# A change to a kernel

A Trainium2 kernel in raw Bass. Each change is traced through the code before it is run; then its result is given, and at the end why.

## The inputs

From the reference program:

~~~python
D_MODEL = 1024
BATCH = 1
SEQ = 512
DEPTH = 2
HEAD_DIM = 64
A_GROUPS = ((128, 1), (512, 4), (2048, 16))
A_HEADS_PER_GROUP = 4
A_N_GROUPS = len(A_GROUPS)
A_WIDTH = A_N_GROUPS * A_HEADS_PER_GROUP * HEAD_DIM
A_OUT = A_HEADS_PER_GROUP * HEAD_DIM
BLK = 128
B_CHUNK = 128
B_GROUPS = 4
B_WIDTH = 512
B_GROUP_DIM = B_WIDTH // B_GROUPS
C_WINDOWS = (2, 4, 8, 16)
C_GROUPS = len(C_WINDOWS)
C_WIDTH = 512
C_GROUP_DIM = C_WIDTH // C_GROUPS
N_BRANCH = 3
D_FF = 2816
EPS = 1e-6
Q_OFF = 0
K_OFF = Q_OFF + A_WIDTH
V_OFF = K_OFF + A_WIDTH
UB_OFF = V_OFF + A_WIDTH
VB_OFF = UB_OFF + B_WIDTH
C_OFF = VB_OFF + B_WIDTH
G_OFF = C_OFF + C_WIDTH
IN_WIDTH = G_OFF + N_BRANCH * D_MODEL
kernel_name = "hybrid_dilated_gmlp_pool_macaron"
_drawn_inputs = setup_inputs
def setup_inputs(seed: int = 0) -> dict:
    key = jax.random.key(seed)
    ks = jax.random.split(key, 32)
    f32 = jnp.float32
    nrm = lambda k, shape, fan_in: jax.random.normal(k, shape, f32) * (fan_in ** -0.5)
    gain = lambda k, shape: 1.0 + 0.05 * jax.random.normal(k, shape, f32)
    small = lambda k, shape: 0.01 * jax.random.normal(k, shape, f32)
    L = DEPTH
    return {
        "x": jax.random.normal(ks[0], (BATCH, SEQ, D_MODEL), f32),
        "ffn1_norm": gain(ks[1], (L, D_MODEL)),
        "ffn1_w_gate": nrm(ks[2], (L, D_MODEL, D_FF), D_MODEL),
        "ffn1_w_up": nrm(ks[3], (L, D_MODEL, D_FF), D_MODEL),
        "ffn1_w_down": nrm(ks[4], (L, D_FF, D_MODEL), D_FF),
        "mix_norm": gain(ks[5], (L, D_MODEL)),
        "w_in": nrm(ks[6], (L, D_MODEL, IN_WIDTH), D_MODEL),
        "b_gate": small(ks[7], (L, N_BRANCH * D_MODEL)),
        "b_ln_g": gain(ks[8], (L, B_WIDTH)),
        "b_ln_b": small(ks[9], (L, B_WIDTH)),
        "b_w_s": nrm(ks[10], (L, B_GROUPS, B_CHUNK, B_CHUNK), B_CHUNK),
        "b_b_s": gain(ks[11], (L, B_GROUPS, B_CHUNK)),
        "c_w": nrm(ks[12], (L, C_GROUPS, C_GROUP_DIM, C_GROUP_DIM), C_GROUP_DIM),
        "c_scale": gain(ks[13], (L, C_GROUPS, C_GROUP_DIM)),
        "w_proj_a": nrm(ks[14], (L, A_OUT, D_MODEL), A_OUT),
        "w_proj_b": nrm(ks[15], (L, B_WIDTH, D_MODEL), B_WIDTH),
        "w_proj_c": nrm(ks[16], (L, C_WIDTH, D_MODEL), C_WIDTH),
        "w_out": nrm(ks[17], (L, D_MODEL, D_MODEL), D_MODEL),
        "ffn2_norm": gain(ks[18], (L, D_MODEL)),
        "ffn2_w_gate": nrm(ks[19], (L, D_MODEL, D_FF), D_MODEL),
        "ffn2_w_up": nrm(ks[20], (L, D_MODEL, D_FF), D_MODEL),
        "ffn2_w_down": nrm(ks[21], (L, D_FF, D_MODEL), D_FF),
        "final_norm": gain(ks[22], (D_MODEL,)),
    }
def setup_inputs(seed=0):
    import zlib
    import numpy as np
    out = dict(_drawn_inputs(seed))
    spreads = {}
    factors = {'b_gate': 8.0,
     'b_ln_g': 4.196,
     'b_ln_b': 31.628,
     'b_b_s': 2.793,
     'c_scale': 2.969,
     'ffn2_norm': 3.483}
    for name, (base, spread) in spreads.items():
        noise = np.random.default_rng([zlib.crc32(name.encode()), seed]).standard_normal(out[name].shape)
        drawn = base * np.exp(spread * noise) if base else spread * noise
        out[name] = __import__('jax').numpy.asarray(drawn.astype(out[name].dtype))
    for name, factor in factors.items():
        out[name] = (out[name] * factor).astype(out[name].dtype)
    return out
~~~

## The kernel

This version passes the check below. Parts that the changes do not touch are left out, as marked.

~~~python
from contextlib import ExitStack, contextmanager
import concourse.bass as bass
from concourse import mybir
F32 = mybir.dt.float32
F32R = mybir.dt.float32r
BF16 = mybir.dt.bfloat16
I32 = mybir.dt.int32
ALU = mybir.AluOpType
ACT = mybir.ActivationFunctionType
P = 128
EPS = 1e-6
HEAD_DIM = 64
# ... lines 13 to 20 left out
UNIT_K = 8
UNIT_N = 256
class Count:
    def __init__(self, start=0):
        self.base, self.local, self.outer = start, 0, []
# ... lines 26 to 32 left out
        self.base, self.local = self.base + self.local + i * per, 0
    def leave(self, rounds, per):
        base, local = self.outer.pop()
        self.base, self.local = base, local + rounds * per
# ... lines 37 to 46 left out
def trunk(nc, x, ffn1_norm, ffn1_w_gate, ffn1_w_up, ffn1_w_down, mix_norm, w_in, b_gate, b_ln_g,
          b_ln_b, b_w_s, b_b_s, c_w, c_scale, w_proj_a, w_proj_b, w_proj_c, w_out, ffn2_norm,
          ffn2_w_gate, ffn2_w_up, ffn2_w_down, final_norm, out):
    DEPTH, D, FF = ffn1_w_gate.shape
    S = x.shape[1]
    KD = D // P
    KF = FF // P
    FF_UNITS = FF // UNIT_N
    D_PAIRS = D // UNIT_N
    TILES = S // P
    A_OUT = HEADS * HEAD_DIM
    A_WIDTH = GROUPS * A_OUT
    BW = b_ln_g.shape[1]
    KA, KB = A_OUT // P, BW // P
    Q_OFF, K_OFF, V_OFF = 0, A_WIDTH, 2 * A_WIDTH
    UB_OFF = 3 * A_WIDTH
    VB_OFF, C_OFF, G_OFF = UB_OFF + BW, UB_OFF + 2 * BW, UB_OFF + 3 * BW
    ATT = HEADS * RES
# ... lines 65 to 74 stand in the diff
    T1_, T3_, T2_, T4_, B11_, B21_, B22_ = (i * Q for i in range(7))
    A11_, A12_, A22_, S1_, S2_, S3_, S4_ = range(7)
    HI_ORDER = (A11_, A12_, A22_, S1_, S3_, S2_, S4_)
    assert (S, D, TILES, RES, KD) == (4 * P, 8 * P, 4, 4, 8) and len(DOWN_K) == 3
    assert FF % UNIT_N == 0 and D_PAIRS == 4 and BW == 2 * UNIT_N == S
    with ExitStack() as ctx:
        base = 16512
        def at(name, offset, cols, dt=F32):
            return nc.alloc_sbuf_tensor_at(name, [P, cols], dt, offset=base + offset)
        KB_ = 1024
# ... lines 85 to 87 left out
        raw = [at(f"raw{s}", (48 + 8 * s) * KB_, UNIT_K * UNIT_N) for s in range(2)]
        w_hi = [at(f"w_hi{s}", (64 + 16 * s) * KB_, UNIT_K * UNIT_N, F32R) for s in range(2)]
        w_lo = [at(f"w_lo{s}", (72 + 16 * s) * KB_, UNIT_K * UNIT_N, F32R) for s in range(2)]
# ... lines 91 to 93 left out
        gs, us = wide[:, S:3 * S], wide[:, 3 * S:5 * S]
# ... lines 95 to 99 left out
        M = 118 * KB_
        act_hi = at("act_hi", M, UNIT_K * S, F32R)
        act_lo = at("act_lo", M + 16 * KB_, UNIT_K * S, F32R)
# ... lines 103 to 105 left out
        raw7 = at("raw7", 16 * KB_, UNIT_K * UNIT_N)
        hi_d = at("hi_d", 32 * KB_, UNIT_K * UNIT_N, F32R)
        raw7_lo = at("raw7_lo", 16 * KB_, UNIT_K * UNIT_N, F32R)
        raw_lo = [at(f"raw_lo{s}", (48 + 8 * s) * KB_, UNIT_K * UNIT_N, F32R) for s in range(2)]
# ... lines 110 to 132 left out
        vT = [at("vT0", M + 20 * KB_, 2 * S), at("vT1", M + 36 * KB_, 2 * S), us]
# ... lines 134 to 192 left out
        side_evacuated = [sem(f"side_evacuated{s}") for s in range(2)]
# ... lines 194 to 203 left out
        act_hi_made = sem("act_hi_made")
        act_ready = sem("act_ready")
        w_sT_made = sem("w_sT_made")
# ... lines 207 to 237 left out
        s_ready = sem("s_ready")
# ... lines 239 to 241 left out
        TURNS_AT = (38, 76, 114, 152, 185, 217, 249, 281)
        MASK_STEPS = 1 + P // RES + (RES - 1) + 3 * RES
        OUT_DVE = ((0, 0, D // 2), (0, D // 2, D), (2, 0, D), (3, 0, D // 2))
        OUT_ACT = ((1, 0, D // 2), (1, D // 2, D), (3, D // 2, D))
        SUMS_AT = D - P
        OUT_BANKS = (0, 2, 0, 1)
        def index7(n):
            return n - PART_AT[1 if n < PART_AT[2] else 2]
        def buffers7(n, s0):
# ... lines 251 to 260 stand in the diff
            return t[:, at_col:at_col + Q].rearrange("p (k n) -> p k n", n=P)
        def pair(t, d, n=2 * S):
            return t[:, bass.ds(d * (2 * S), n)]
        @block.sync
        def _(sp):
            counts = dict(split_made=Count())
            def first_quarters():
                counts["split_made"].next()
                for q in range(D_PAIRS):
# ... lines 270 to 273 left out
            for vec in (ffn1_norm, final_norm, mix_norm, ffn2_norm, b_gate, c_scale):
                if len(vec.shape) == 1:
                    src = vec.rearrange("(k p) -> k p", p=P)
                elif len(vec.shape) == 2:
# ... lines 278 to 284 left out
            def load(parts):
                slot = load.slot
                sp.wait_ge(split_made, counts["split_made"].next())
                n = sum(src.shape[2] for src in parts)
                dst = raw[slot][:, 0:UNIT_K * n].rearrange("p (k n) -> p k n", n=n)
                for c, src in reversed(list(enumerate(parts))):
                    w = src.shape[2]
                    sp.dma_start(dst[:, 0:src.shape[1], c * w:(c + 1) * w], src).then_inc(raw_loaded[slot], 16)
                load.slot = 1 - slot
            load.slot = 0
# ... lines 295 to 297 left out
            def load7(src, i):
                dst = load7.dst[i % 3]
                sp.dma_start(dst[:, 0:src.shape[1] * UNIT_N].rearrange("p (k n) -> p k n", n=UNIT_N), src).then_inc(loaded7[i % 3], 16)
            def load_ffn(layer, w_gate, w_up, w_down, opened):
                s0 = 1 - load.slot if opened else load.slot
                g0 = counts["split_made"].now() - opened
                load7.dst = (raw7, raw[1 - s0], raw[s0])
                def split_of(n):
# ... lines 306 to 315 stand in the diff
                        if n < opened:
                            continue
                        src = view((w_gate, w_up)[j % 2], layer, (p0 + j // 2) * UNIT_N, UNIT_N)
                        if b == 0:
                            load([src])
                        else:
                            free7[n][0](free7[n][1])
                            load7(src, index7(n))
                            counts["split_made"].next()
                            load.slot = 1 - load.slot
                    k0, k1 = DOWN_K[b]
                    for d in range(D_PAIRS):
                        n = PART_AT[b] + 2 * (p1 - p0) + d
                        src = view(w_down, layer, d * UNIT_N, UNIT_N, k0, k1)
                        if b == 0:
                            load([src])
                            continue
                        free7[n][0](free7[n][1])
                        counts["split_made"].next()
# ... lines 335 to 341 stand in the diff
            load.slot = 1
            for layer in range(DEPTH):
                load_ffn(layer, ffn1_w_gate, ffn1_w_up, ffn1_w_down, 1)
                for off in (C_OFF, UB_OFF, VB_OFF):
                    for u in range(2):
                        load([view(w_in, layer, off + u * UNIT_N, UNIT_N)])
                for u in range(GROUPS):
                    load([view(w_in, layer, V_OFF + u * UNIT_N, UNIT_N)])
                for jp in range(2):
                    for a in QK_UNITS:
                        views = [view(w_in, layer, (Q_OFF if c < GROUPS else K_OFF) + (c % GROUPS) * A_OUT + jp * P, P)
                                 for c in a]
                        if jp == 0 and a == QK_UNITS[2]:
                            load(views[0:1])
                            load(views[1:2])
                        else:
                            load(views)
                def load_merge(col):
                    for g in range(3):
                        load([view(w_in, layer, G_OFF + g * D + col, UNIT_N)])
                    for w in (w_proj_b, w_proj_a, w_proj_c):
                        load([view(w, layer, col, UNIT_N)])
# ... lines 364 to 366 left out
                with rounds(sp, D_PAIRS // 2, counts, split_made=2) as half:
                    for d in range(2):
                        load([view(w_out, layer, half * (2 * UNIT_N) + d * UNIT_N, UNIT_N)])
                load_ffn(layer, ffn2_w_gate, ffn2_w_up, ffn2_w_down, 0)
                if layer < DEPTH - 1:
                    load([view(ffn1_w_gate, layer + 1, 0, UNIT_N)])
# ... lines 373 to 377 left out
        def _(pool):
# ... lines 379 to 399 left out
            for r in range(RES):
                m0 = masks[:, r * KEYS:r * KEYS + S]
                for sign, base_ in ((1, r), (-1, WINDOW0 - r)):
                    nc.gpsimd.affine_select(out=m0, in_=m0, compare_op=ALU.is_ge, fill=MASKED, base=base_,
                                            pattern=[[-sign, RES], [-RES * sign, P]],
                                            channel_multiplier=RES * sign).then_inc(mask_step, 1)
                    n += 1
                    pool.wait_ge(mask_step, n)
                m1 = masks[:, r * KEYS + S:r * KEYS + S + P]
                nc.gpsimd.affine_select(out=m1, in_=m1, compare_op=ALU.is_ge, fill=MASKED, base=0,
                                        pattern=[[-1, P]], channel_multiplier=1).then_inc(mask_step, 1)
# ... lines 411 to 417 stand in the diff
        def _(pe):
            counts = {k: Count() for k in ("ev0", "ev1", "sv0", "sv1", "h", "acc", "act", "w_sT", "pooled",
                                           "vb", "p", "pT", "head", "y", "merged", "unit7", "s")}
            counts["unit"] = Count(2)
            pe_slot = [0]
            def begin(s):
                pe.wait_ge(evacuated[s], counts[f"ev{s}"].next())
                return psum[s]
            def begin_side(s):
                pe.wait_ge(side_evacuated[s], counts[f"sv{s}"].next())
                return side[s]
            def unit():
                pe.wait_ge(split_made, counts["unit"].next())
                slot = pe_slot[0]
                pe_slot[0] = 1 - slot
                return w_hi[slot], w_lo[slot]
            def columns(dst, w, x_hi, x_lo, ks, first, last, x_k0=0, need=None, pause=None, halves=False):
                whi, wlo = w
# ... lines 436 to 438 left out
                for at, (c, k) in enumerate(order):
# ... lines 440 to 445 left out
                    for n, (l, r) in enumerate(((whi, x_hi), (whi, x_lo), (wlo, x_hi))):
# ... lines 447 to 452 left out
            def one_column(o, w):
                whi, wlo = w
                for k in range(KD):
                    for n, (l, r) in enumerate(((whi, h_hi), (whi, h_lo), (wlo, h_hi))):
# ... lines 457 to 484 left out
            def unit7(n, s0):
                s = n % 2
                o, o2 = begin(s), begin_side(s)
                _, w_lo_, _, t, hi = buffers7(n, s0)
# ... lines 489 to 507 left out
            def ffn():
                s0 = 1 - pe_slot[0]
# ... lines 510 to 512 left out
                for n in range(2, 2 * PART_PAIRS[0][1]):
                    columns(begin(n % 2), unit(), h_hi, h_lo, range(KD), True, True).then_inc(unit_done, 1)
                for b, (p0, p1) in enumerate(PART_PAIRS):
                    if b == 1:
                        pe.wait_ge(s_ready, counts["s"].next())
                    if b > 0:
                        for n in range(PART_AT[b], PART_AT[b] + 2 * (p1 - p0)):
                            unit7(n, s0)
                    def need_act(k):
                        if k % 2 == 0:
                            pe.wait_ge(act_ready, counts["act"].next())
                    for d in range(D_PAIRS):
# ... lines 525 to 531 stand in the diff
            pe.wait_ge(consts_made, 3)
            def turn_in(d, o):
                pe.wait_ge(x_loaded[d], 16)
                for c in range(2):
                    for t in range(TILES):
                        a = d * (2 * S) + t * UNIT_N + c * P
                        mm = nc.tensor.transpose(o[:, c * S + t * P:c * S + (t + 1) * P], x_in[:, a:a + P], ident[:, :])
                mm.then_inc(turned, 1)
            turn_in(0, begin_side(0))
# ... lines 541 to 545 left out
            for q in range(D_PAIRS):
# ... lines 547 to 551 left out
                else:
                    whi, wlo = unit()
                for c in range(2):
                    for k in (2 * q, 2 * q + 1):
# ... lines 556 to 558 left out
                        for n, (l, r) in enumerate(((w_hi[0], h_hi), (w_hi[0], h_lo), (w_lo[0], h_hi))):
# ... lines 560 to 564 left out
            for layer in range(DEPTH):
# ... lines 566 to 589 left out
                def rows(s, n):
                    o = begin(s)
                    whi, wlo = unit()
                    for t in range(TILES):
                        d = o[:, t * UNIT_N:t * UNIT_N + n]
                        for k in range(KD):
                            b = slice(k * n, (k + 1) * n)
                            for m, (l, r) in enumerate(((h_hi, whi), (h_lo, whi), (h_hi, wlo))):
# ... lines 598 to 639 left out
                def project_to(end):
                    for q in range(stream["at"], end):
# ... lines 642 to 647 left out
                        whi, wlo = stream["w"]
                        l, r = ((whi, h_hi), (whi, h_lo), (wlo, h_hi))[n]
# ... lines 650 to 669 left out
                def turn_pair(n):
                    pe.wait_ge(p_made, counts["p"].next())
                    if n == 0:
                        pe.wait_ge(side_evacuated[1], counts["sv1"].now(1))
# ... lines 674 to 681 left out
                def value_pair(n):
                    jp, r = divmod(n, RES)
                    pe.wait_ge(pT_made, counts["pT"].next())
                    pe.wait_ge(side_evacuated[0], counts["sv0"].now(1 if n == PAIRS - 1 else 0))
# ... lines 686 to 743 left out
        def _(act):
# ... lines 745 to 747 left out
            slot = [0]
            def split(k=UNIT_K, n=UNIT_N, parts=1):
                s = slot[0]
                slot[0] = 1 - s
                act.wait_ge(raw_loaded[s], counts[f"raw{s}"].next(16 * parts))
                act.wait_ge(unit_done, counts["unit"].now(2))
                nc.scalar.activation(w_hi[s][:, 0:k * n], raw[s][:, 0:k * n], ACT.Copy).then_inc(hi_made, 1)
            def taken(s):
                if s < 2:
                    act.wait_ge(evacuated[s], counts[f"ev{s}"].next())
                else:
                    act.wait_ge(side_evacuated[s - 2], counts[f"se{s - 2}"].next())
            def input_hi(gain, d):
                for c in range(2):
                    a = bass.ds(d * (2 * S) + c * S, S)
                    mm = nc.scalar.activation(h_hi[:, a], xT[:, a], ACT.Copy,
                                              scale=table[:, bass.ds(gain + 2 * d + c, 1)])
                mm.then_inc(h_hi_made, 1)
            def square(d, sq):
                nc.scalar.activation(sq[:, :], pair(xT, d), ACT.Square).then_inc(sq_made, 1)
            def residual(gain, d, s):
                taken(s)
                square(d, us)
                input_hi(gain, d)
            def last_residual(d, s):
                if d == D_PAIRS - 1:
                    act.wait_ge(x_half, 1)
                    nc.scalar.activation(us[:, 0:S], xT[:, 2 * d * S:(2 * d + 1) * S], ACT.Square).then_inc(sq_made, 1)
                    taken(s)
                    nc.scalar.activation(us[:, S:2 * S], xT[:, (2 * d + 1) * S:(2 * d + 2) * S], ACT.Square).then_inc(sq_made, 1)
                else:
                    taken(s)
                    square(d, us)
            def root(cols=None):
                counts["sd0"].next()
                act.wait_ge(side_evacuated[0], counts["se0"].next())
# ... lines 784 to 786 left out
            def step(k=UNIT_K, n=UNIT_N, parts=1):
                split(k, n, parts)
                counts["unit"].next()
            widths = [k1 - k0 for k0, k1 in DOWN_K]
            def ffn(layer, gain, last):
                g0 = counts["unit"].now()
                s0 = 1 - slot[0] if last else slot[0]
                def sums_hi(made, which):
                    act.wait_ge(s_made, counts["s"].now(made))
                    for q in which:
                        a = slice(q * KH * HALF, (q + 1) * KH * HALF)
# ... lines 798 to 809 stand in the diff
                    act.wait_ge(evacuated[0], counts["ev0"].next())
                    silu()
# ... lines 812 to 826 stand in the diff
                    nc.scalar.activation(dst, src, ACT.Copy).then_inc(hi_made, 1)
                def hi_b1(n):
                    w_raw, w_lo_, t, t_lo, w = buffers7(n, s0)
                    i = index7(n) % 3
                    act.wait_ge(loaded7[i], counts[f"l{i}"].next(16))
                    hi(w[:, B11_:B11_ + 2 * Q].rearrange("p (h k n) -> p h k n", h=2, n=P), blocks(w_raw)[:, :, :, 0, :])
                def hi_t123(n):
                    w_raw, w_lo_, t, t_lo, w = buffers7(n, s0)
                    act.wait_ge(t_made, counts["t"].next())
                    hi(w[:, 0:3 * Q], t[:, 0:3 * Q])
                def hi_rest(n):
                    w_raw, w_lo_, t, t_lo, w = buffers7(n, s0)
                    act.wait_ge(t_made, counts["t"].next())
                    hi(w[:, T4_:T4_ + Q], t[:, T4_:T4_ + Q])
                    hi(tile7(w, B22_), blocks(w_raw)[:, 1, :, 1, :])
                def up_hi(i):
# ... lines 843 to 851 stand in the diff
                    else:
                        act.wait_ge(raw_loaded[r], counts[f"raw{r}"].next(16))
                    act.wait_ge(unit_done, counts["unit"].now(2))
                    a = slice(0, k * UNIT_N)
                    hi(w[:, a], (raw7 if d == 1 else raw[r])[:, a])
                for i in range(PART_PAIRS[0][1]):
                    inner(i)
                    inner_hi(i)
                for b, (p0, p1) in enumerate(PART_PAIRS):
                    n0, k = PART_AT[b], 2 * (p1 - p0)
                    if b > 0:
                        for n in range(n0, n0 + k):
                            m = counts["unit7"].now()
                            counts["unit7"].next()
                            if n == n0:
                                done(n - 1)
                                hi_b1(n + 1)
                                hi_t123(n + 1)
                            elif n % 2:
                                counts["ev0"].next()
# ... lines 872 to 878 stand in the diff
                                if n > n0:
# ... lines 880 to 898 stand in the diff
                            hi_rest(n0 + k + D_PAIRS)
                        elif not last or layer < DEPTH - 1:
                            split()
                        counts["unit"].next()
                        if not final:
                            counts[f"ev{d % 2}"].next()
                        elif last and layer == DEPTH - 1:
                            last_residual(d, d % 2)
# ... lines 907 to 909 left out
                if last:
                    if layer < DEPTH - 1:
                        split()
# ... lines 913 to 916 left out
            nc.scalar.activation(table[:, 0:GAINS], psum[0][:, 0:GAINS], ACT.Copy).then_inc(table_made, 1)
            act.wait_ge(table_made, 1)
            X_IN = (side[0], side[1], psum[1], side[0])
            def first_input(d, c):
                if c == 0:
                    act.wait_ge(turned, d + 1)
                nc.scalar.activation(h_hi[:, (2 * d + c) * S:(2 * d + c + 1) * S], X_IN[d][:, c * S:(c + 1) * S], ACT.Copy,
                                     scale=table[:, T_FFN1 + 2 * d + c:T_FFN1 + 2 * d + c + 1]).then_inc(first_h_hi, 1)
            def first_weights(q):
                a = slice(q * 2 * UNIT_N, (q + 1) * 2 * UNIT_N)
                act.wait_ge(first_loaded[q], 16)
                nc.scalar.activation(w_hi[0][:, a], raw[0][:, a], ACT.Copy).then_inc(first_hi, 1)
            def keep(d, taken_):
                act.wait_ge(first_h, 2 * d + 2)
                nc.scalar.activation(pair(xT, d), X_IN[d][:, :], ACT.Copy).then_inc(taken_, 1)
# ... lines 932 to 943 left out
            keep(1, side_evacuated[1])
            keep(2, evacuated[1])
            slot[0] = 1
            split()
            keep(3, side_evacuated[0])
# ... lines 949 to 952 left out
            nc.scalar.activation(table[:, GAINS:N_VEC], side[1][:, GAINS:N_VEC], ACT.Copy).then_inc(side_evacuated[1], 1)
            act.wait_ge(side_evacuated[1], counts["se1"].next())
            for layer in range(DEPTH):
# ... lines 956 to 967 left out
                nc.scalar.activation(w_sT[:, :], side[1][:, 0:KB * P], ACT.Copy).then_inc(side_evacuated[1], 1)
                step()
                counts["ev1"].next()
                def pool_hi(s):
# ... lines 972 to 974 left out
                    for c in range(2):
                        g = 2 * s + c
                        mm = nc.scalar.activation(yc_hi[:, g * S:(g + 1) * S], side[s][:, c * S:(c + 1) * S], ACT.Copy,
                                                  scale=table[:, bass.ds(T_CSCALE + layer * KB + g, 1)])
                    mm.then_inc(yc_hi_made, 1)
                for u in range(2):
                    step()
                    act.wait_ge(evacuated[u], counts[f"ev{u}"].next())
                    nc.scalar.activation(pair(ub, u), pair(ub, u), ACT.Gelu).then_inc(gelu_made, 1)
# ... lines 984 to 994 left out
                def gating_hi(s):
                    act.wait_ge(yb_made, counts["yb"].next())
                    nc.scalar.activation(pair(yb_hi, s), gs[:, :], ACT.Copy).then_inc(yb_hi_made, 1)
                act.wait_ge(ln_var_made, counts["ln"].next())
                nc.scalar.activation(ln_rs, ln_rs, ACT.Sqrt).then_inc(ln_std_made, 1)
                def take_values(u):
                    s = V_SIDES[u]
                    act.wait_ge(side_done[s], counts[f"sd{s}"].next())
                    nc.scalar.activation(
                        v[:, :].rearrange("p (r n) -> p r n", r=RES)[:, :, u * UNIT_N:(u + 1) * UNIT_N],
                        side[s][:, :].rearrange("p (r n) -> p r n", r=RES), ACT.Copy).then_inc(side_evacuated[s], 1)
# ... lines 1006 to 1027 left out
                def head_hi(n):
# ... lines 1029 to 1031 left out
                    nc.scalar.activation(dst, side[1][:, KEYS:KEYS + P], ACT.Copy).then_inc(ya_hi_made, 1)
# ... lines 1033 to 1042 left out
                def take_turned():
                    act.wait_ge(pT_written, counts["pT_written"].next())
                    nc.scalar.activation(pT[0][:, :], side[1][:, 0:KEYS], ACT.Copy).then_inc(pT_made, 1)
                    act.wait_ge(pT_written, counts["pT_written"].next())
                    nc.scalar.activation(pT[1][:, :], side[0][:, 0:KEYS], ACT.Copy).then_inc(side_evacuated[0], 1)
# ... lines 1048 to 1071 left out
                def project(d, col):
# ... lines 1073 to 1079 left out
                    nc.scalar.activation(pair(m_hi, d), gate[0][:, :], ACT.Copy).then_inc(merged_hi_made, 1)
                project(0, bias_col)
                with rounds(act, D_PAIRS - 1, counts, unit=6, raw0=48, raw1=48, ev0=3, ev1=3, merged=1) as i:
                    col = bias_col + i * 2 + 2
                    for g in range(3):
                        step(KB if g == 2 else UNIT_K)
# ... lines 1086 to 1095 left out
            for n, (t, c0, c1) in enumerate(OUT_ACT):
                act.wait_ge(turned, D_PAIRS + t + 1)
                nc.scalar.activation(x_out[:, t * D + c0:t * D + c1], (side + psum)[t][:, c0:c1], ACT.Copy,
# ... lines 1099 to 1102 left out
        def _(dve):
            counts = {k: Count() for k in ("unit", "hi", "step", "h_hi", "sq", "acc", "side0", "side1", "std", "rstd",
                                           "silu", "act_hi", "gelu", "ln_std", "yc_hi", "yb_hi", "exp",
# ... lines 1106 to 1108 left out
            slot = [0]
            def side_out(s, ins):
                ins.then_inc(side_evacuated[s], 1)
# ... lines 1112 to 1115 left out
            def split(k=UNIT_K, n=UNIT_N):
                s = slot[0]
                slot[0] = 1 - s
                dve.wait_ge(hi_made, counts["hi"].next())
                a = slice(0, k * n)
                nc.vector.tensor_tensor(w_lo[s][:, a], raw[s][:, a], w_hi[s][:, a].bitcast(F32),
                                        ALU.subtract).then_inc(split_made, 1)
            def step(k=UNIT_K, n=UNIT_N):
                split(k, n)
                done()
            def done():
# ... lines 1127 to 1135 left out
            def residual(scale, gain, d, s):
                take(scale, d, s)
                add_squares(us)
                input_lo(gain, d)
            def last_residual(scale, d, s):
                if d == D_PAIRS - 1:
                    for c in range(2):
                        if c == 0:
                            dve.wait_ge(last_half_done, DEPTH * 2 * D_PAIRS)
                        else:
                            done()
# ... lines 1147 to 1151 left out
                    for c in range(2):
                        dve.wait_ge(sq_made, counts["sq"].next())
                        dve.wait_ge(acc_ready, counts["acc"].now())
                        nc.vector.tensor_tensor(acc[:, :], acc[:, :], us[:, c * S:(c + 1) * S], ALU.add).then_inc(acc_ready, 1)
                        counts["acc"].next()
                else:
                    take(scale, d, s)
                    add_squares(us)
# ... lines 1160 to 1163 left out
            def take(scale, d, s):
                x_, src = pair(xT, d), (psum + side)[s][:, :]
# ... lines 1166 to 1172 left out
                else:
                    v_ = side_out(s - 2, i_)
                    dve.wait_ge(side_evacuated[s - 2], v_)
# ... lines 1176 to 1201 left out
            def ffn(layer, own, gain, last):
                g0 = counts["unit"].now()
                s0 = 1 - slot[0] if last else slot[0]
# ... lines 1205 to 1220 left out
                def sums_lo(which):
                    for q in which:
                        dve.wait_ge(s_hi_made, counts["s_hi"].next())
                        a = slice(q * KH * HALF, (q + 1) * KH * HALF)
                        i_ = nc.vector.tensor_tensor(s_lo[:, a], s_sum[:, a], s_hi[:, a].bitcast(F32), ALU.subtract)
                    return i_
                def while_up(i):
                    if i == 1:
                        normalise_input(range(KH))
# ... lines 1230 to 1237 stand in the diff
                        dve.wait_ge(s_made, layer * 6 + (3 if last else 0) + 1)
# ... lines 1239 to 1249 stand in the diff
                    if not (first and not last):
                        split()
                    if first:
                        split()
                        inverse_root(False)
# ... lines 1255 to 1261 stand in the diff
                    dve.wait_ge(evacuated[1], v_)
                    dve.wait_ge(silu_made, counts["silu"].next())
                    nc.vector.tensor_tensor(us[:, :], us[:, :], gs[:, :], ALU.mult).then_inc(act_made, 1)
                    act_lo_part(i)
                    behind_pair(i)
                def t_sums(n):
                    w_raw, w_lo_, t, t_lo, w = buffers7(n, s0)
                    i = index7(n) % 3
                    dve.wait_ge(loaded7[i], counts[f"l{i}"].next(16))
# ... lines 1271 to 1278 left out
                def lo_first(n):
                    w_raw, w_lo_, t, t_lo, w = buffers7(n, s0)
                    dve.wait_ge(hi_made, counts["hi"].next())
                    nc.vector.tensor_tensor(blocks(w_lo_)[:, :, :, 0, :], blocks(w_raw)[:, :, :, 0, :], w[:, B11_:B11_ + 2 * Q].bitcast(F32)
                                            .rearrange("p (h k n) -> p h k n", h=2, n=P), ALU.subtract).then_inc(part_made, 1)
                    dve.wait_ge(hi_made, counts["hi"].next())
                    nc.vector.tensor_tensor(t_lo[:, 0:3 * Q], t[:, 0:3 * Q], w[:, 0:3 * Q].bitcast(F32),
                                            ALU.subtract).then_inc(part_made, 1)
                def lo_rest(n):
                    w_raw, w_lo_, t, t_lo, w = buffers7(n, s0)
                    dve.wait_ge(hi_made, counts["hi"].next())
                    nc.vector.tensor_tensor(t_lo[:, T4_:T4_ + Q], t[:, T4_:T4_ + Q], w[:, T4_:T4_ + Q].bitcast(F32),
# ... lines 1291 to 1298 stand in the diff
                    nc.vector.tensor_tensor(lo[:, a], (raw7 if d == 1 else raw[r])[:, a], w[:, a].bitcast(F32),
                                            ALU.subtract).then_inc(split_made, 1)
                    if d == 1:
                        counts["l0"].next(16)
                def two_halves(t):
                    return t.rearrange("p (h t) -> p h t", h=2)
                def twice(t):
                    return t.unsqueeze(1).broadcast_to([P, 2, HALF])
                def unit7(b, n, n0, k, pending):
                    s = n % 2
                    m = counts["unit7"].now()
                    counts["unit7"].next()
                    dst = us if s else gs
# ... lines 1312 to 1318 stand in the diff
                                                  two_halves(psum[s][:, 0:S]), twice(p1_copy), ALU.add))
                    if n < n0 + k - 1:
                        lo_rest(n + 1)
                    dve.wait_ge(product_done, 6 * m + 5)
                    chain(nc.vector.tensor_tensor(two_halves(u34[:, :]), two_halves(psum[s][:, S:2 * S]), twice(u2), ALU.add))
                    evac(s, nc.vector.tensor_tensor(dst[:, 3 * HALF:], psum[s][:, 3 * HALF:], u34[:, 0:HALF], ALU.add))
                    if pending is not None:
                        act_lo_part(pending)
                    if n < n0 + k - 2:
                        t_sums(n + 2)
                    done()
                    v_ = side_out(s, nc.vector.tensor_tensor(dst[:, HALF:3 * HALF], side[s][:, 0:S], u34[:, :], ALU.add))
                    if s == 1:
                        dve.wait_ge(side_evacuated[1], v_)
                        dve.wait_ge(silu_made, counts["silu"].next())
                        nc.vector.tensor_tensor(us[:, :], us[:, :], gs[:, :], ALU.mult).then_inc(act_made, 1)
                for i in range(PART_PAIRS[0][1]):
                    inner(i)
                for b, (p0, p1) in enumerate(PART_PAIRS):
                    n0, k = PART_AT[b], 2 * (p1 - p0)
                    if b > 0:
# ... lines 1340 to 1363 stand in the diff
                            done()
                        if not final:
                            take(0.5, d, d % 2)
                        elif last and layer == DEPTH - 1:
                            last_residual(0.5, d, d % 2)
                        else:
                            residual(0.5, gain, d, d % 2)
                if last:
                    if layer < DEPTH - 1:
                        split()
            handed = 100
            for s_, n in ((evacuated[0], 1), (evacuated[1], 1), (side_evacuated[0], 1), (side_evacuated[1], 1),
                          (split_made, 2), (unit_done, 2), (head_made, 1)):
                for _ in range(n):
# ... lines 1378 to 1388 left out
            def first_weights(q):
                a = slice(q * 2 * UNIT_N, (q + 1) * 2 * UNIT_N)
                dve.wait_ge(first_hi, q + 1)
                nc.vector.tensor_tensor(w_lo[0][:, a], raw[0][:, a], w_hi[0][:, a].bitcast(F32),
# ... lines 1393 to 1396 left out
            side_out(0, nc.vector.tensor_copy(pair(xT, 0), side[0][:, :]))
# ... lines 1398 to 1409 left out
            slot[0] = 1
            split()
# ... lines 1412 to 1420 left out
            for layer in range(DEPTH):
# ... lines 1422 to 1444 left out
                for u in range(2):
                    if u == 0:
                        split()
# ... lines 1448 to 1452 left out
                    done()
# ... lines 1454 to 1457 left out
                    split()
                    pool_sums(2 * u + 1)
                for u in range(2):
                    if u == 1:
                        split()
                    done()
                    evac(u, scaled(two(pair(ub, u)), u))
# ... lines 1465 to 1469 left out
                for u in range(2):
                    split()
# ... lines 1472 to 1490 left out
                split()
# ... lines 1492 to 1496 left out
                def gating(s):
# ... lines 1498 to 1505 left out
                    dve.wait_ge(side_evacuated[s], v_)
                    nc.vector.tensor_tensor(gs[:, :], gs[:, :], pair(ub, s), ALU.mult).then_inc(yb_made, 1)
                    dve.wait_ge(yb_hi_made, counts["yb_hi"].next())
                    nc.vector.tensor_tensor(pair(yb_lo, s), gs[:, :], pair(yb_hi, s).bitcast(F32),
# ... lines 1510 to 1518 left out
                for u in range(GROUPS):
                    if u > 0:
                        split()
# ... lines 1522 to 1527 left out
                    done()
# ... lines 1529 to 1561 left out
                def score_max(n):
# ... lines 1563 to 1565 left out
                    dve.wait_ge(side_evacuated[0], v_)
# ... lines 1567 to 1581 left out
                def take_half(h):
# ... lines 1583 to 1585 left out
                    else:
                        done()
# ... lines 1588 to 1592 left out
                for n in range(PAIRS):
# ... lines 1594 to 1598 left out
                    if n < 4:
                        take_half((0, 2, 3, 5)[n])
                        split()
                        if n in (0, 2):
                            take_half((1, None, 4)[n])
                    elif n in (4, 7):
                        take_half(6 if n == 4 else 10)
                        take_half(7 if n == 4 else 11)
                    elif n == 5:
                        split()
                        take_half(8)
                    else:
                        take_half(9)
                        split(KB)
                head_lo(PAIRS - 1)
                def project(d):
# ... lines 1615 to 1619 left out
                    split()
                    dve.wait_ge(evacuated[0], v_)
                    chain(nc.vector.tensor_tensor(gate[0][:, :], gate[0][:, :], gate[1][:, :], ALU.add))
                    done()
# ... lines 1624 to 1628 left out
                    nc.vector.tensor_tensor(pair(m_lo, d), gate[0][:, :], pair(m_hi, d).bitcast(F32),
                                            ALU.subtract).then_inc(merged_ready, 1)
                project(0)
                with rounds(dve, D_PAIRS - 1, counts, unit=6, hi=6, ev0=3, ev1=3, step=1, gate=3, merged=1) as i:
                    for g in range(3):
                        step(KB if g == 2 else UNIT_K)
# ... lines 1635 to 1671 left out
~~~

## The check

Each version is built for the chip and then run in the instruction-level simulator with its race detector on. The run must end, and the outputs must be finite and agree with the reference within bounds. A version can fail by a data race, a semaphore race, a deadlock, NaN or inf, wrong values, a read of memory that it has not written, or a refusal by the build. The simulator fills memory that was never written with NaN and refuses most reads of bytes that still belong to an earlier tile.

## Change 1, to the kernel above

~~~diff
--- before.py
+++ after.py
@@ -65,10 +65,9 @@
     PAIRS = ATT // 2
     KEYS = S + 2 * P
     QK_UNITS = ((0, 1), (2, 3), (4, 5))
-    DOWN_K = [(k, min(k + UNIT_K, KF)) for k in range(0, KF, UNIT_K)]
-    PART_PAIRS = ((0, 4), (4, 8), (8, 11))
-    PART_AT = (0, 12, 24)
-    FF_ALL = 34
+    PART_PAIRS = ((0, 3), (3, 7), (7, 11))
+    PART_AT = (0, 10, 22)
+    DOWN_K = [(2 * p0, 2 * p1) for p0, p1 in PART_PAIRS]
     HALF = x.shape[1] // 2
     KH = KD // 2
     Q = KH * P
@@ -251,10 +250,8 @@
             i = index7(n)
             return ((raw7, raw[1 - s0], raw[s0])[i % 3], (raw7_lo, raw_lo[1 - s0], raw_lo[s0])[i % 3],
                     t7_sum[s0][i % 3], t7_lo[s0][i % 3], (hi7_0, hi7_1[s0])[i % 2])
-        def home_d(b, d, w):
-            if d > 0:
-                return w, w_hi[w], w_lo[w]
-            return (w, hi_d, w_lo[w]) if b == 1 else (1 - w, hi_d, w_hi[w])
+        def home_d(d, w):
+            return w, w_hi[w] if d else hi_d, w_lo[w]
         def blocks(t):
             return t[:, :].rearrange("p (h k c n) -> p h k c n", h=2, k=KH, c=2)
         def tile7(t, at_col):
@@ -306,10 +303,11 @@
                     sp.wait_ge(split_made, g0 + n + 3)
                 def done(n):
                     sp.wait_ge(unit_done, g0 + n + 3)
-                free7 = {12: (done, 7), 13: (split_of, 11), 14: (split_of, 10), 15: (done, 12), 16: (done, 13), 17: (done, 14),
-                         18: (done, 15), 19: (done, 16), 20: (done, 17), 21: (done, 18), 22: (split_of, 20), 23: (done, 19),
-                         24: (split_of, 21), 25: (split_of, 23), 26: (split_of, 22), 27: (done, 24), 28: (done, 25),
-                         29: (done, 26), 30: (done, 28), 31: (done, 27), 32: (done, 29), 33: (split_of, 30)}
+                free7 = {10: (done, 5), 11: (split_of, 9), 12: (split_of, 8), 13: (done, 10), 14: (done, 11), 15: (done, 12),
+                         16: (done, 13), 17: (done, 14), 18: (done, 15), 19: (done, 16), 20: (split_of, 18), 21: (done, 17),
+                         22: (split_of, 19), 23: (split_of, 21), 24: (split_of, 20), 25: (done, 22), 26: (done, 23),
+                         27: (done, 24), 28: (done, 25), 29: (done, 26), 30: (done, 27), 31: (done, 28), 32: (split_of, 30),
+                         33: (done, 29)}
                 for b, (p0, p1) in enumerate(PART_PAIRS):
                     for j in range(2 * (p1 - p0)):
                         n = PART_AT[b] + j
@@ -335,7 +333,7 @@
                         if d == 1:
                             load7(src, 0)
                         else:
-                            r = home_d(b, d, load.slot)[0]
+                            r = home_d(d, load.slot)[0]
                             dst = raw[r][:, 0:(k1 - k0) * UNIT_N].rearrange("p (k n) -> p k n", n=UNIT_N)
                             sp.dma_start(dst, src).then_inc(raw_loaded[r], 16)
                         load.slot = 1 - load.slot
@@ -411,7 +409,7 @@
                 n += 1
             assert n == MASK_STEPS
             for layer in range(DEPTH):
-                pool.wait_ge(side_evacuated[1], 4 + layer * 4 + (2 * layer + 1) * 7)
+                pool.wait_ge(side_evacuated[1], 4 + layer * 4 + (2 * layer + 1) * (PART_PAIRS[2][1] - PART_PAIRS[1][0]))
                 nc.gpsimd.affine_select(out=w_sT[:, :], in_=w_sT[:, :], compare_op=ALU.is_ge, fill=0.0, base=0,
                                         pattern=[[0, KB], [1, CHUNK]], channel_multiplier=-1).then_inc(w_sT_made, 1)
         @block.tensor
@@ -525,7 +523,7 @@
                         o = begin(d % 2)
                         whi, wlo = unit()
                         if d == 0 and b > 0:
-                            whi, wlo = home_d(b, d, s0)[1:]
+                            whi, wlo = home_d(d, s0)[1:]
                         ks = range(2 * (p1 - p0))
                         columns(o, (whi, wlo), act_hi, act_lo, ks, True, True, need=need_act if d == 0 else None,
                                 halves=b == len(PART_PAIRS) - 1).then_inc(unit_done, 1)
@@ -798,12 +796,12 @@
                         nc.scalar.activation(s_hi[:, a], s_sum[:, a], ACT.Copy).then_inc(s_hi_made, 1)
                 def silu():
                     nc.scalar.activation(gs[:, :], gs[:, :], ACT.Silu).then_inc(silu_made, 1)
-                def inner(i, k_next=UNIT_K):
+                def inner(i):
                     first = i == 0
                     if not (first and not last):
                         split()
                     counts["unit"].next()
-                    split(k_next)
+                    split(UNIT_K if i < PART_PAIRS[0][1] - 1 else DOWN_K[0][1])
                     counts["unit"].next()
                     if first:
                         root()
@@ -812,15 +810,11 @@
                     counts["ev1"].next()
                     if i == 2:
                         sums_hi(1, HI_ORDER[0:2])
-                    elif i == 3:
-                        sums_hi(3, HI_ORDER[4:6])
                 def inner_hi(i):
                     act.wait_ge(act_made, counts["act"].next())
-                    nc.scalar.activation(pair(act_hi, i % 4), us[:, :], ACT.Copy).then_inc(act_hi_made, 1)
+                    nc.scalar.activation(pair(act_hi, i), us[:, :], ACT.Copy).then_inc(act_hi_made, 1)
                     if i == 2:
                         sums_hi(2, HI_ORDER[2:4])
-                    elif i == 3:
-                        sums_hi(3, HI_ORDER[6:7])
                 def done(n):
                     act.wait_ge(unit_done, g0 + n + 3)
                 def hi(dst, src):
@@ -843,9 +837,9 @@
                     counts["ev1"].next()
                     counts["se1"].next()
                     act.wait_ge(act_made, counts["act"].next())
-                    nc.scalar.activation(pair(act_hi, i % 4), us[:, :], ACT.Copy).then_inc(act_hi_made, 1)
-                def split_d(b, k, d):
-                    r, w, _ = home_d(b, d, slot[0])
+                    nc.scalar.activation(pair(act_hi, i), us[:, :], ACT.Copy).then_inc(act_hi_made, 1)
+                def split_d(k, d):
+                    r, w, _ = home_d(d, slot[0])
                     slot[0] = 1 - slot[0]
                     if d == 1:
                         act.wait_ge(loaded7[0], counts["l0"].next(16))
@@ -872,7 +866,7 @@
                                 act.wait_ge(side_evacuated[0], counts["se0"].next())
                                 silu()
                             else:
-                                up_hi(p0 + (n - n0) // 2 - 1)
+                                up_hi((n - n0) // 2 - 1)
                             act.wait_ge(product_done, 6 * m + 1)
                             nc.scalar.activation(p1_copy, side[n % 2][:, S:S + HALF], ACT.Copy).then_inc(p1_copied, 1)
                             if n < n0 + k - 1:
@@ -880,19 +874,21 @@
                                     done(n - 1)
                                 hi_rest(n + 1)
                             else:
-                                split_d(b, k, 0)
+                                split_d(k, 0)
                             if n < n0 + k - 2:
                                 act.wait_ge(product_done, 6 * m + 2)
                                 hi_b1(n + 2)
                                 act.wait_ge(product_done, 6 * m + 5)
                                 hi_t123(n + 2)
                             counts["unit"].next()
-                        up_hi(p1 - 1)
+                        up_hi(p1 - p0 - 1)
                     final = b == len(PART_PAIRS) - 1
                     for d in range(D_PAIRS):
                         end = d == D_PAIRS - 1
                         if not end:
-                            split_d(b, k, d + 1) if b > 0 else split()
+                            split_d(k, d + 1) if b > 0 else split(k)
+                            if b == 0 and d < 2:
+                                sums_hi(3, HI_ORDER[4:6] if d == 0 else HI_ORDER[6:7])
                         elif not final:
                             hi_b1(n0 + k + D_PAIRS)
                             hi_t123(n0 + k + D_PAIRS)
@@ -1230,8 +1226,6 @@
                     elif i == 2:
                         sums_a()
                         nc.vector.memset(small[:, 126:127], 0.0).then_inc(s_made, 1)
-                    elif i == 3:
-                        sums_lo(HI_ORDER[0:2])
                 def behind_pair(i):
                     if i == 1:
                         normalise_input(range(KH, KD)).then_inc(s_made, 1)
@@ -1239,11 +1233,10 @@
                     elif i == 2:
                         sums_b().then_inc(s_made, 1)
                         dve.wait_ge(s_made, layer * 6 + (3 if last else 0) + 3)
-                    elif i == 3:
-                        sums_lo(HI_ORDER[2:4])
+                        sums_lo(HI_ORDER[0:1])
                 def act_lo_part(i):
                     dve.wait_ge(act_hi_made, counts["act_hi"].next())
-                    nc.vector.tensor_tensor(pair(act_lo, i % 4), us[:, :], pair(act_hi, i % 4).bitcast(F32),
+                    nc.vector.tensor_tensor(pair(act_lo, i), us[:, :], pair(act_hi, i).bitcast(F32),
                                             ALU.subtract).then_inc(act_ready, 1)
                 def inner(i):
                     first = i == 0
@@ -1255,7 +1248,7 @@
                     done()
                     evac(0, scaled(two(gs[:, :]), 0))
                     if not first:
-                        split()
+                        split(UNIT_K if i < PART_PAIRS[0][1] - 1 else DOWN_K[0][1])
                     while_up(i)
                     done()
                     v_ = evac(1, scaled(two(us[:, :]), 1))
@@ -1291,8 +1284,8 @@
                                             ALU.subtract).then_inc(part_made, 1)
                     dve.wait_ge(hi_made, counts["hi"].next())
                     nc.vector.tensor_tensor(blocks(w_lo_)[:, 1, :, 1, :], blocks(w_raw)[:, 1, :, 1, :], tile7(w, B22_).bitcast(F32), ALU.subtract).then_inc(split_made, 1)
-                def split_d(b, k, d):
-                    r, w, lo = home_d(b, d, slot[0])
+                def split_d(k, d):
+                    r, w, lo = home_d(d, slot[0])
                     slot[0] = 1 - slot[0]
                     dve.wait_ge(hi_made, counts["hi"].next())
                     a = slice(0, k * UNIT_N)
@@ -1312,7 +1305,7 @@
                     if n < n0 + k - 1:
                         lo_first(n + 1)
                     else:
-                        split_d(b, k, 0)
+                        split_d(k, 0)
                     dve.wait_ge(product_done, 6 * m + 3)
                     dve.wait_ge(p1_copied, m + 1)
                     chain(nc.vector.tensor_tensor(wide[:, :].rearrange("p (q t) -> p q t", t=HALF)[:, 0:3 + 4 * s:2 + 4 * s, :],
@@ -1340,24 +1333,24 @@
                         pending = None
                         for n in range(n0, n0 + k):
                             unit7(b, n, n0, k, pending)
-                            pending = p0 + (n - n0) // 2 if n % 2 else None
-                        act_lo_part(p1 - 1)
+                            pending = (n - n0) // 2 if n % 2 else None
+                        act_lo_part(p1 - p0 - 1)
                     final = b == len(PART_PAIRS) - 1
                     if final:
                         clear_acc()
                     for d in range(D_PAIRS):
                         end = d == D_PAIRS - 1
                         if not end:
-                            split_d(b, k, d + 1) if b > 0 else split()
+                            split_d(k, d + 1) if b > 0 else split(k)
                         elif not final:
                             lo_first(n0 + k + D_PAIRS)
                             lo_rest(n0 + k + D_PAIRS)
                         elif not last or layer < DEPTH - 1:
                             split()
-                        if b == 0 and d == 0:
-                            sums_lo(HI_ORDER[4:6])
-                        elif b == 0 and d == 1:
-                            sums_lo(HI_ORDER[6:7]).then_inc(s_ready, 1)
+                        if b == 0 and d < 2:
+                            sums_lo(HI_ORDER[1 + 2 * d:3 + 2 * d])
+                        elif b == 0 and d == 2:
+                            sums_lo(HI_ORDER[5:7]).then_inc(s_ready, 1)
                         if not final and d >= 2:
                             t_sums(n0 + k + d + 2)
                         if not (final and end and last and layer == DEPTH - 1):
~~~

### Trace

1. Hunks in order.
 - Constants: `PART_PAIRS` (0,3),(3,7),(7,11); `PART_AT` (0,10,22); `DOWN_K` derived; `FF_ALL` removed.
 - `home_d` loses `b`.
 - `free7` is rebuilt, and SP's down-load home changes.
 - Pool's wait on `side_evacuated[1]` is computed.
 - PE's weight choice at d = 0.
 - ACT: widths of `split`, `sums_hi` moved, `act_hi` pair index made local.
 - DVE: the same for `split`, `sums_lo`, `act_lo`, `pending`; `s_ready` moves to d = 2.

2. Numbering. Part 0: units 0..5, downs 6..9. Part 1: 10..17, downs 18..21. Part 2: 22..29, downs 30..33. The total is 34, as before. `DOWN_K` = (0,6),(6,14),(14,22), so three entries satisfy the assert and `act_hi`'s eight k-blocks suffice. Every part starts at an even unit, so `n % 2` and the slot parity hold.

3. `free7`, part 1. Even units sit in slot s0. `buffers7` cycles raw7, raw[1-s0], raw[s0]. Unit 10 takes raw7 behind `(done, 5)`, part 0's last full-input unit. Unit 11 takes raw[1-s0], last held by 9: `split_of 9`. Unit 12 takes raw[s0], held by 8: `split_of 8`. Units 13..17 each wait for the unit three earlier. Down 18 goes to raw[s0], last used by 15: `(done, 15)`. Down 19 goes to raw7 after 16: `(done, 16)`. Down 20 goes to raw[s0] after 18: `split_of 18`. Down 21 goes to raw[1-s0] after 17: `(done, 17)`. Each entry names the right holder.

4. `free7`, part 2. 22: raw7 after 19. 23: raw[1-s0] after 21. 24: raw[s0] after 20. 25..29 wait on 22..26. 30: raw[s0] after 27. 31: raw7 after 28. 32: after 30. 33: raw[1-s0] after 29. All match. The following ordinary load takes raw[s0], whose holder is 32, as ordinary alternation expects.

5. Does `home_d` without `b` fit part 2? The old exception served six units ending at index 5, whose raw buffer is raw[s0]. Part 2 now ends at index 7, as part 1 does, whose buffer is raw[1-s0]. So raw[w] with w = s0 is correct at d = 0. `hi_d` and `w_lo[s0]` are then used exactly as in part 1, with index 7 on `hi7_1[s0]`. PE takes `home_d(d, s0)[1:]`, the same pair. SP, ACT and DVE pass their slot, which is s0 at an even unit. The three agree.

6. Can raw7 be overwritten too early? It is at 16..24 KiB; what else is there is in left-out lines. `done(5)` alone no longer implies that DVE passed `sums_b`, since `behind_pair(2)` follows unit 5's evacuation. However, SP first issues the load of unit 9, and `load` waits for the split of unit 7. DVE makes that split at d = 0, after `behind_pair(2)` in its program, and that block itself waits for `s_made` +3. The load of unit 10 is therefore behind the sums.

7. Split look-ahead and widths. In ffn1, units 0 and 1 are split on entry; inner(0) splits 2, inner(1) 3 and 4, inner(2) 5 and 6. In ffn2, inner(0) splits 1 and 2, then the same. The second split of inner(2) is unit 6, the first down, and both engines use `DOWN_K[0][1]` = 6. It loads 6 k-blocks into raw, so a width of 8 would have read stale blocks; 6 does not. Units 7, 8, 9 use `split(k)` with k = 6 on both engines. PE reads `range(6)`.

8. Sums. ACT produces two at inner(2), two at inner_hi(2), two at d = 0, one at d = 1: seven. DVE consumes 1 at `behind_pair(2)`, then `HI_ORDER[1:3]`, `[3:5]`, `[5:7]`: seven, in the same order. The first wait is met by ACT's inner(2). At d = 0 three are needed and ACT's fourth precedes its d = 0 split. At d = 1 five are needed and d = 0 gives six. At d = 2 seven are needed and d = 1 gives the seventh. No cycle arises: ACT's two moved calls need `s_made` 3, which DVE gives before its d = 0 split.

9. If `s_lo` shares bytes with `s_sum`, does the early `sums_lo(HI_ORDER[0:1])` spoil A11 for `sums_b`? The line above it waits for `s_made` +3, `sums_b`'s own increment, so those reads are complete.

10. `s_ready` now follows `HI_ORDER[5:7]` at d = 2. PE waits for it once at b = 1, before unit 10. PE's downs 6..9 do not need it, so DVE can reach d = 2. DVE then runs `t_sums(10)`: it needs load 10, behind the split of 7 and done(5), both past. At d = 3, `t_sums(11)` needs the split of 9, made at d = 2. No deadlock.

11. `act` indices. In part 0, pairs 0..2 are written and `need_act` waits at k = 0, 2, 4: three increments. Parts 1 and 2 write pairs 0..3: four each. `up_hi((n - n0) // 2 - 1)` gives 0, 1, 2 at n0+2, +4, +6, and `up_hi(p1 - p0 - 1)` gives 3. DVE's `pending` is 0 at n0+1 and is consumed in n0+2; its last is 3. The old `% 4` would have been wrong with p0 = 3; it is gone from every printed use.

12. Pool. `side_evacuated[1]` rises once per odd seven-product unit: 4 + 4 = 8 per ffn. The expression 11 - 3 = 8 matches. Layer 1 has three ffns before it, factor 3. The other waits that count seven-product units use `counts` or `m`, with m counted per unit. `layer * 6` on `s_made` stays three per ffn. The mixer's `rounds` constants do not include ffn units.

13. Prefetch at part ends: `n0 + k + D_PAIRS` is 10 for b = 0 and 22 for b = 1. `t_sums(n0 + k + d + 2)` gives 10, 11 and 22, 23. `loaded7[0]` receives the three index loads plus d = 1 per part, and both ACT and DVE advance `l0` for each.

14. Remaining unseen: uses of `FF_ALL`, of `widths`, and the `halves` order inside `columns` with eight blocks instead of six. The printed lines show no remaining use of `FF_ALL`. Operand types, engines and tile extents are unchanged.

15. Weighing: no printed line shows a fault. The riskiest access is the raw7 load of unit 10 after the shortened part 0; it is closed by `load`'s wait on the split of unit 7 before it. Next is the early in-place low part, closed by the `s_made` +3 wait. One more pair per ffn goes through the seven-product form, a small rounding change. The forecast is a pass.

Verdict before the run: it passes the check (chance of passing: 84 in 100).

### Result

The version passed the check. It also gave the right result on a Trainium2 chip.

## Why change 1 passed

A near version failed with a data race:

~~~text
RaceCondition: Single-core race (core 0)
WRITE(w_sT_104) without proper synchronization with prior op READ(act_lo_67) which is PE instruction #2008, but this WRITE is only synchronized with PE instructions through #2003.
Prior Instruction I-2974 :  PE Matmult out=[dt.float32@psum0_set:[[1024, 128], [1, 512]]] in=[dt.float32r@act_lo_67_set+512:[[4096, 128], [1, 512]], dt.float32r@hi_d_72_set+256:[[2048, 128], [1, 128]]] start_tensor_calc=False stop_tensor_calc=False tile_size=(128, 128) tile_position=(0, 0) 
[cut]
~~~

From that version to this one:

~~~diff
--- before.py
+++ after.py
@@ -410,5 +410,5 @@
             assert n == MASK_STEPS
             for layer in range(DEPTH):
-                pool.wait_ge(side_evacuated[1], 4 + layer * 4 + (2 * layer + 1) * 7)
+                pool.wait_ge(side_evacuated[1], 4 + layer * 4 + (2 * layer + 1) * (PART_PAIRS[2][1] - PART_PAIRS[1][0]))
                 nc.gpsimd.affine_select(out=w_sT[:, :], in_=w_sT[:, :], compare_op=ALU.is_ge, fill=0.0, base=0,
                                         pattern=[[0, KB], [1, CHUNK]], channel_multiplier=-1).then_inc(w_sT_made, 1)
~~~

The easiest place to break is Pool's write of `w_sT`, held back only by a bare count on `side_evacuated[1]`. In parts 1 and 2, each odd unit's `side_out` raises it once. The old parts held 4 + 3 = 7 such units per ffn; `PART_PAIRS` (0,3),(3,7),(7,11) gives 4 + 4 = 8. The new wait computes 11 - 3 = 8, so its values are 12 for layer 0 and 4 + 4 + 24 = 32 for layer 1. In layer 0 the printed increments are one from the hand-over, one from `keep(1, ...)`, one from the `table` copy, eight from units, and then ACT's copy into `w_sT`, which is the twelfth.

The near version kept `* 7`, giving 11 and 29. Eleven is already reached at unit 29's evacuation, before the down products of part 2. The message shows a write of `w_sT_104` over bytes of `act_lo_67` that PE #2008 reads, ordered only through #2003. The prior matmul reads `hi_d_72`, PE's weight at d = 0 when b > 0. The printed part of the message does not name the writer, but the one line that differs is the wait before Pool's `affine_select`, and with it the race is gone, so that is the write. The message does not name the layer and part either; a write ordered only up to five PE instructions before a down product at d = 0 fits layer 0, part 2, where 11 is reached at unit 29. The rule comes from code and message: a counted wait must include every earlier increment up to the producer it stands for.

The trace in hindsight. The forecast was right. Step 12 decided it: 8 odd units per ffn, factor 3 for layer 1, matching 11 - 3. It accepted the constant 4 without recounting and did not say that a lower value frees Pool to write `w_sT` while PE still reads `act_lo`. Step 15 then named the raw7 load as riskiest and left the Pool wait out. Step 9 rested on an "if" about `s_lo` and `s_sum` sharing bytes, and step 14 left `widths`, other uses of `FF_ALL` and the inside of `columns` open. The simulator pass settles that none of these breaks the check; the separate chip run gave the right result.

To carry over. When a change moves work between parts of a loop, recount every literal semaphore threshold on other engines that counts that work, and name the increment that should meet it and the aliased bytes it protects.
